# A change to a kernel

A Trainium2 kernel in raw Bass. Each change is traced through the code before it is run; then its result is given, and at the end why.

## The inputs

From the reference program:

~~~python
D_MODEL = 1024
BATCH = 1
SEQ = 256
DEPTH = 2
POOL_WINDOWS = (2, 4, 8, 16)
POOL_GROUP = 128
POOL_WIDTH = POOL_GROUP * len(POOL_WINDOWS)
ATTN_HEADS = 8
HEAD_DIM = 64
ATTN_WIDTH = ATTN_HEADS * HEAD_DIM
MOBA_BLOCK = 256
MOBA_TOPK = 3
Q_CHUNK = 64
RNN_BLOCKS = 10
RNN_BLOCK = 128
RNN_WIDTH = RNN_BLOCKS * RNN_BLOCK
RNN_CONV = 4
RG_C = 8.0
D_FF = 2816
FFN_CONV = 3
EPS = 1e-6
NEG_INF = -1e30
N_EVEN = (DEPTH + 1) // 2
N_ODD = DEPTH // 2
N_MIXERS = 2
N_SSD_LAYERS = (DEPTH + N_MIXERS - 1) // N_MIXERS
N_MLA_LAYERS = DEPTH // N_MIXERS
N_SUBLAYERS = 3
FFN_RES_WEIGHT = 0.5
NORM_EPS = 1e-6
SSD_EXPAND = 2
D_INNER = SSD_EXPAND * D_MODEL
SSD_HEAD_DIM = 64
SSD_HEADS = D_INNER // SSD_HEAD_DIM
SSD_GROUPS = 8
SSD_HEADS_PER_GROUP = SSD_HEADS // SSD_GROUPS
SSD_STATE = 128
SSD_CONV = 5
SSD_CHUNK = 128
SSD_CONV_CH = D_INNER + 2 * SSD_GROUPS * SSD_STATE
SSD_IN = D_INNER + SSD_CONV_CH + 2 * SSD_HEADS
SSD_NORM_GROUP = D_INNER // SSD_GROUPS
MLA_HEADS = 16
def setup_inputs(seed=0):
    out = dict(first_inputs(seed))
    for name, value in second_inputs(seed + 1).items():
        if name != "x":
            out[name + "_2"] = value
    return out
def setup_inputs(seed=0):
    import zlib
    import numpy as np
    out = dict(_drawn_inputs(seed))
    spreads = {}
    factors = {'pa_q_gain': 4.872,
     'pa_k_gain': 5.288,
     'rg_conv_b': 2.82,
     'rg_b_a': 8.0,
     'rg_b_x': 8.0,
     'ffn_conv_b': 4.939,
     'ssd_conv_b_2': 7.462,
     'ssd_d_2': 8.0,
     'ssd_norm_g_2': 3.054,
     'mla_q_norm_g_2': 8.0,
     'mla_kv_norm_g_2': 7.453,
     'mla_q_head_g_2': 8.0,
     'mla_k_head_g_2': 8.0}
    for name, (base, spread) in spreads.items():
        noise = np.random.default_rng([zlib.crc32(name.encode()), seed]).standard_normal(out[name].shape)
        drawn = base * np.exp(spread * noise) if base else spread * noise
        out[name] = jnp.asarray(drawn.astype(out[name].dtype))
    for name, factor in factors.items():
        out[name] = (out[name] * factor).astype(out[name].dtype)
    return out
~~~

## The kernel

This version passes the check below. Parts that the changes do not touch are left out, as marked.

~~~python
from contextlib import ExitStack
import numpy as np
import concourse.bass as bass
from concourse import mybir
F32 = mybir.dt.float32
F32R = mybir.dt.float32r
I32 = mybir.dt.int32
BF16 = mybir.dt.bfloat16
ALU = mybir.AluOpType
ACT = mybir.ActivationFunctionType
AX = mybir.AxisListType
P = 128
T = 256
# ... lines 14 to 21 left out
RNN = 10
HEADS1, HD1 = 8, 64
SSD_H, SSD_G = 32, 8
MLA_H = 16
EPS = 1e-6
# ... lines 27 to 84 left out
class Steps:
# ... lines 86 to 91 left out
    def wait(self, n):
        self.eng.wait_ge(self.sem, n if self.off is None else self.off + n)
    def link(self, ins):
        self.wait(self.put(ins))
# ... lines 96 to 100 left out
def plus(a, i, k):
    return a if i is None else i * k + a
def build(nc, x, slabs, par, con, tab, small, cvec, pos, wmod, out):
    with ExitStack() as ctx:
# ... lines 105 to 120 left out
        A1 = sb("A1", [P, 16, T])
        A2 = sb("A2", [P, 16, T])
        S = sb("S", [P, 4096])
        PAR = sb("PAR", [P, NPAR])
# ... lines 125 to 129 left out
        MOD = sb("MOD", [P, 2 * 72])
# ... lines 131 to 134 left out
        tiny = sb("tiny", [P, 256])
# ... lines 136 to 138 left out
        cols = sb("cols", [P, 4, 64])
# ... lines 140 to 146 left out
        EX = over("EX", [P, 2, 6, P], F32, hh_at + 16 * T * 4)
# ... lines 148 to 150 left out
        SW = A2[:, 0:12, :].rearrange("p a (b c) -> p (a b) c", c=P)
        INV = A2[:, 12:16, :]
        DIST = A1[:, 8:10, :].rearrange("p a t -> p (a t)")
        VT1 = A1[:, 10:14, :].rearrange("p (k a) t -> p k (a t)", k=2)
        VT2 = A2[:, 0:8, :].rearrange("p (k a) t -> p k (a t)", k=2)
        KPS, KR = A2[:, 8, :], A2[:, 9, :]
# ... lines 157 to 160 left out
        bank = [ctx.enter_context(nc.psum_tensor(f"bank{b}", [P, 512], F32)) for b in range(8)]
        names = """par_loaded late_loaded hi_ready lo_ready slab_used even_evacuated odd_evacuated
            x_ready h_ready pair_summed resid_ready squares_ready squares_folded sum_ready norm_ready
            diag_ready spread_ready scaled_ready xh_ready lin_ready gelu_ready first_queries vec_steps act_steps pool_steps
            identr_ready cond_ready cond_loaded mod_summed mod_taken mod_ready zero_ready
            angle_ready table_ready decay_z decay_u decay_l c4_ready
            qk_squares qk_sum qk_var qk_norm v_kept v_turned vt_ready pooled pool_mixed pool_kept
            cat_hi scores_ready shift_ready exp_ready prob_ready turn_ready turned_ready
            head_ready head_kept
# ... lines 170 to 176 stand in the diff
        q = {name: sem(name) for name in names}
        raw_loaded = [sem(f"raw_loaded{k}") for k in range(RAW)]
        mod_loaded = [sem(f"mod_loaded{k}") for k in range(2)]
        evacuated = (q["even_evacuated"], q["odd_evacuated"])
        block = ctx.enter_context(nc.Block())
        def col(name, k=0, i=None, step=0):
            at = COL[name] + k
            return PAR[:, at:at + 1] if i is None else PAR[:, bass.ds(i * step + at, 1)]
# ... lines 185 to 188 left out
        ident, ones = con_mat("ident"), con_mat("ones")
# ... lines 190 to 192 left out
        def _(sp):
# ... lines 194 to 196 left out
            def load(k, n, i=None):
                sp.wait_ge(q["lo_ready"], plus(2 * (n - RAW + 1), i, 2 * RAW))
                src = slabs[n] if i is None else slabs[i * RAW + n]
# ... lines 200 to 213 left out
        def _(pe):
            mm = nc.tensor.matmul
            def three(dst, n, j, xh, xl, start):
                k = n % SPLIT
                wh, wl = hi[:, k, j * P:(j + 1) * P], lo[:, k, j * P:(j + 1) * P]
                mm(dst, wh, xh, start=start, stop=False, skip_group_check=True)
                mm(dst, wh, xl, start=False, stop=False, skip_group_check=True)
                return mm(dst, wl, xh, start=False, stop=False, skip_group_check=True)
            def up_slab(stage, s, i=None):
                n = N0[stage] + s
                if s >= 4 or i is not None:
# ... lines 225 to 241 left out
            def up_stage(stage, preps, between=None):
                loops = SLABS[stage] // 4 - 1 if SLABS[stage] >= 16 and between is None else 0
                first_up_slab(stage, preps)
                for s in range(1, 4 if loops else SLABS[stage]):
                    up_slab(stage, s)
                    if between is not None:
# ... lines 248 to 254 left out
            def down_slab(stage, s, i=None):
                n = N0[stage] + s
                pe.wait_ge(q["h_ready"], plus(HID[stage] + s + 1, i, 4))
                for kk in range(2):
                    pe.wait_ge(q["lo_ready"], plus(2 * n + kk + 1, i, 8))
                    for m in range(KD):
                        if i is None:
                            xh, xl = HH[:, 2 * s + kk, :], HL[:, 2 * s + kk, :]
                        else:
                            xh = HH[:, bass.ds(i * 8 + 2 * s + kk, 1), :].rearrange("p a t -> p (a t)")
                            xl = HL[:, bass.ds(i * 8 + 2 * s + kk, 1), :].rearrange("p a t -> p (a t)")
# ... lines 266 to 272 stand in the diff
                       skip_group_check=True)
                loops = SLABS[stage] // 4 if SLABS[stage] > 8 else 0
                if loops:
                    with pe.Fori(0, loops) as i:
# ... lines 277 to 282 stand in the diff
                pe.wait_ge(q["h_ready"], HID[stage] + s + 1)
                pe.wait_ge(q["lo_ready"], 2 * n + 2)
                for m in range(KD):
                    for kk in range(2):
                        last = three(bank[4 + m // 2][:, m % 2 * T:(m % 2 + 1) * T], n, kk * KD + m,
                                     HH[:, 2 * s + kk, :], HL[:, 2 * s + kk, :], start=False)
                    if m % 2 and m < KD - 1:
                        last.then_inc(q["pair_summed"], 1)
                last.then_inc(q["slab_used"], 1)
            norms = [0]
            def norm(bank_of_sums=3):
# ... lines 294 to 297 left out
                for m in (0, 1, 6, 7):
                    if m >= 6:
                        pe.wait_ge(q["squares_ready"], 8 * k + m + 1)
                    for j in range(2):
                        last = mm(sums[:, j:j + 1], S[:, m * T + j * P:m * T + (j + 1) * P], ones[:, 0:1],
                                  start=(m == 0 and j == 0), stop=False, skip_group_check=True)
                last.then_inc(q["sum_ready"], 1)
                pe.wait_ge(q["diag_ready"], k + 1)
                mm(bank[4][:, 0:T], ones, R[:, 0:T], start=True, stop=True).then_inc(q["spread_ready"], 1)
            def attention(done, heads, query, key, value, pairs):
                def scores(h):
                    if h >= 2:
                        pe.wait_ge(q["exp_ready"], done + h - 1)
                    for j in range(2):
                        last = mm(bank[h % 2][:, j * T:(j + 1) * T], query(h, j), key(h),
                                  start=(j == 0), stop=(j == 1), skip_group_check=True)
                    last.then_inc(q["scores_ready"], 1)
                def turn(h):
# ... lines 316 to 318 left out
                    for k in range(2):
                        for j in range(2):
                            at = (h % 2) * 512 + j * T + k * P
                            last = nc.tensor.transpose(bank[2 + h % 2][:, k * T + j * P:k * T + (j + 1) * P],
                                                       S[:, at:at + P], ident)
                    last.then_inc(q["turn_ready"], 1)
                def output(h):
                    pe.wait_ge(q["turned_ready"], done + h + 1)
                    pair, row = h // 2, h % 2 * 64
                    if row == 0 and pair >= 2:
                        pe.wait_ge(q["head_kept"], pairs + pair - 1)
                    for k in range(2):
                        at = 1024 + (h % 2) * 512 + k * T
                        last = mm(bank[4 + pair % 2][row:row + 64, 0:T], value(h, k),
                                  S[:, at:at + T], start=(k == 0), stop=(k == 1), skip_group_check=True)
# ... lines 334 to 345 left out
            def qk_sum(s):
                pe.wait_ge(q["qk_squares"], s - 1)
                mm(bank[2 + s][:, :], con_mat("pair64"), S[:, (s - 2) * 512:(s - 1) * 512],
# ... lines 349 to 352 left out
            for j in range(2):
                for v in range(4):
                    last = nc.tensor.transpose(bank[2 + j][:, v * P:(v + 1) * P],
                                               VRAW[:, v, j * P:(j + 1) * P], ident)
# ... lines 357 to 364 left out
            for g in range(4):
                last = mm(bank[6 + g // 2][:, g % 2 * T:(g % 2 + 1) * T], SW[:, g, :],
                          UP[:, 0, g, PAD:PAD + T], start=(g % 2 == 0), stop=(g % 2 == 1),
                          skip_group_check=True)
# ... lines 369 to 372 left out
            down_stage("f0_down")
            norm()
            def gates(s):
# ... lines 376 to 379 left out
                mm(bank[4 + s % 2][:, 0:T], SW[:, 4 + s, :], S[:, at:at + T], start=True, stop=False,
                   skip_group_check=True)
                mm(bank[4 + s % 2][:, T:2 * T], SW[:, 14 + s, :], S[:, at:at + T], start=False,
                   stop=True, skip_group_check=True).then_inc(q["ri_ready"], 1)
            up_stage("rg_in", 4, lambda s: gates(s - 1) if s >= 1 else None)
            gates(RNN - 1)
            down_stage("rg_out")
            norm()
            up_stage("f1_up", 5)
            down_stage("f1_down")
            norm()
            up_stage("g00_up", 6)
            down_stage("g00_down")
            norm()
            def turn_x(r):
                if r >= 4:
                    pe.wait_ge(q["xs_turned"], r - 3)
                for v in range(4):
                    last = nc.tensor.transpose(bank[4 + r % 4][:, v * P:(v + 1) * P],
                                               XS[:, r // 2 * 4 + v, r % 2 * P:(r % 2 + 1) * P], ident)
                last.then_inc(q["xs_turn"], 1)
            def ssd_between(s):
# ... lines 402 to 406 left out
                if s == 22:
                    pe.wait_ge(q["exponents_ready"], 1)
                    pe.wait_ge(q["xs_turned"], 8)
                    for v in range(4):
                        src = S[0:64, 2048 + (v // 2) * T + v % 2 * P:2048 + (v // 2) * T + v % 2 * P + P]
                        last = nc.tensor.transpose(bank[4][:, v * 64:(v + 1) * 64], src,
                                                   CN[0:64, CON["ident"]:CON["ident"] + 64])
                    last.then_inc(q["col_turn"], 1)
            up_stage("ssd_in", 7, ssd_between)
            def expo(h):
                if h >= 2:
                    pe.wait_ge(q["decay_ready"], h - 1)
                b = 2 + 2 * (h % 2)
                for d, (spans, mask) in enumerate([(((0, 0, T), (T, P, P)), 0), (((0, 0, P), (P, 0, T)), 1)]):
                    sel = identr[0:64, 32 * d + h:32 * d + h + 1].to_broadcast([64, P])
                    first = True
                    for at, t0, w in spans:
                        for part in range(2):
                            mm(bank[b + d][:, at:at + w], sel, acr[:, part, t0:t0 + w], start=first,
                               stop=False, skip_group_check=True)
                            first = False
                    for at in (0, T):
                        last = mm(bank[b + d][:, at:at + P], identr[:, :], maskr[:, mask * P:(mask + 1) * P],
                                  start=False, stop=False, skip_group_check=True)
                last.then_inc(q["expo_ready"], 1)
            def cb(g):
                if g >= 2:
                    pe.wait_ge(q["mt_ready"], 4 * (g - 1))
                for j in range(2):
                    last = mm(bank[g % 2][:, j * T:(j + 1) * T], A2[:, g, j * P:(j + 1) * P], A2[:, 8 + g, :],
                              start=(j == 0), stop=(j == 1), skip_group_check=True)
                last.then_inc(q["cb_ready"], 1)
            pe.wait_ge(q["even_evacuated"], EV0["ssd_in"] + 13)
            pe.wait_ge(q["odd_evacuated"], OD0["ssd_in"] + 12)
            pe.wait_ge(q["cols_ready"], 1)
# ... lines 442 to 469 stand in the diff
            norm()
            up_stage("g10_up", 9)
            down_stage("g10_down")
            norm()
            up_stage("mla_in", 10)
            pe.wait_ge(q["lat_kept"], 3)
            for k in range(3):
                mm(bank[4][:, 0:T], ones, S[:, k * T:(k + 1) * T], start=(k == 0), stop=False,
                   skip_group_check=True)
            for k in range(3, 5):
                mm(bank[4][:, T:2 * T], ones, S[:, k * T:(k + 1) * T], start=False, stop=False,
                   skip_group_check=True)
            mm(bank[5][:, 0:T], con_mat("rope_rows"), S[:, 5 * T:6 * T], start=True,
               stop=True).then_inc(q["lat_sum"], 1)
            pe.wait_ge(q["pe_scaled"], 1)
            mm(bank[6][:, 0:T], con_mat("rope_sum"), A1[:, 5, :], start=True,
               stop=True).then_inc(q["rope_summed"], 1)
            pe.wait_ge(q["x_ready"], 88)
            def mq_sum(u):
# ... lines 489 to 491 left out
                mm(bank[4 + u % 2][:, :], con_mat("rows96"), S[:, u % 2 * 512:u % 2 * 512 + 512],
# ... lines 493 to 511 left out
            def mk_sum(u):
# ... lines 513 to 517 left out
                mm(bank[4 + u % 2][:, :], CN[0:64, CON["ones"]:CON["ones"] + P],
# ... lines 519 to 556 left out
        def _(act):
            f = nc.scalar.activation
            def split_hi(n, i=None):
# ... lines 560 to 564 left out
                for h in range(2):
                    at = slice(h * HALF, (h + 1) * HALF)
                    f(hi[:, n % SPLIT, at], raw[:, n % RAW, at], ACT.Copy).then_inc(q["hi_ready"], 1)
            def down_stage(stage, between={}):
                loops = SLABS[stage] // 4 if SLABS[stage] > 8 and not between else 0
                if loops:
                    with act.Fori(0, loops) as i:
                        for s in range(4):
                            split_hi(N0[stage] + s + 2, i)
                for s in range(4 * loops, SLABS[stage] - 1):
                    split_hi(N0[stage] + s + 2)
                    if s in between:
                        between[s]()
            norms = [0]
            def norm(stage, layer=0, shift=None, bank_of_sums=3, then=None):
# ... lines 580 to 582 left out
                for m, w in ((0, 2), (2, 2), (4, 2), (6, 1), (7, 1)):
                    if k:
                        act.wait_ge(q["resid_ready"], 8 * (k - 1) + m + w)
                    f(S[:, m * T:(m + w) * T], X[:, m:m + w, :].rearrange("p a t -> p (a t)"),
                      ACT.Square).then_inc(q["squares_ready"], w)
                act.wait_ge(q["sum_ready"], k + 1)
                f(tiny[:, 52:54], bank[bank_of_sums][:, 0:2], ACT.Sqrt, scale=1.0 / D,
                  bias=tiny[:, 59:60]).then_inc(q["norm_ready"], 1)
                split_hi(N0[stage] + 1)
                for kt in range(KD):
                    act.wait_ge(q["scaled_ready"], 8 * k + kt + 1)
                    if shift is None:
                        f(XH[:, kt, :], S[:, kt * T:(kt + 1) * T], ACT.Copy).then_inc(q["xh_ready"], 1)
                    else:
                        f(XH[:, kt, :], S[:, kt * T:(kt + 1) * T], ACT.Identity,
                          bias=MOD[:, 72 * layer + shift + kt:72 * layer + shift + kt + 1]).then_inc(q["xh_ready"], 1)
                if then is not None:
                    f(tiny[:, 61:62], tiny[:, 60:61], then)
            def conv_ffn(stage, layer):
                def pair(p, i=None):
                    b = p % 2
                    for side in range(2):
# ... lines 605 to 609 left out
                        for m in range(2):
                            k = 2 * p + m + 22 * side
                            last = f(S[:, b * 1024 + side * 512 + m * T:b * 1024 + side * 512 + (m + 1) * T],
                                     bank[n % 4][:, m * T:(m + 1) * T], ACT.Identity,
                                     scale=col(f"fconv{layer}", 88 + k, i, 4),
                                     bias=col(f"fconvb{layer}", k, i, 4))
# ... lines 616 to 626 left out
            def gated_ffn(stage):
                def pair(p, i=None):
# ... lines 629 to 643 left out
            def attention(done, heads, scale, scores, cat, pairs):
                def exps(h):
# ... lines 646 to 648 left out
                    for j in range(2):
                        at = h % 2 * 512 + j * T
                        last = f(S[:, at:at + T], scores(h, j), ACT.Exp, scale=scale,
                                 bias=tiny[:, h % 2 * 8 + 2 + j:h % 2 * 8 + 3 + j],
                                 accum_out=tiny[:, h % 2 * 8 + 4 + j:h % 2 * 8 + 5 + j])
                    last.then_inc(q["exp_ready"], 1)
                def keep_pair(p):
                    act.wait_ge(q["head_ready"], done + 2 * p + 2)
                    f(cat(p), bank[4 + p % 2][:, 0:T], ACT.Copy).then_inc(q["head_kept"], 1)
                exps(0)
                for h in range(heads):
# ... lines 660 to 665 left out
                    f(S[:, at:at + 512], bank[2 + h % 2][:, :], ACT.Copy).then_inc(q["turned_ready"], 1)
# ... lines 667 to 681 left out
            for s in range(8):
                split_hi(s + 2)
                act.wait_ge(q["slab_used"], s + 1)
                if s < 2:
                    if s == 0:
                        act.wait_ge(q["pool_steps"], 1)
                    f(UP[:, 0, 2 * s:2 * s + 2, PAD:PAD + T],
                      bank[s % 4][:, :].rearrange("p (a t) -> p a t", a=2), ACT.Copy).then_inc(evacuated[s % 2], 1)
                elif s < 6:
                    f(S[:, (s - 2) * 512:(s - 1) * 512], bank[s % 4][:, :],
                      ACT.Square).then_inc(q["qk_squares"], 1)
                else:
                    f(VRAW[:, 2 * (s - 6):2 * (s - 5), :],
                      bank[s % 4][:, :].rearrange("p (a t) -> p a t", a=2), ACT.Copy).then_inc(evacuated[s % 2], 1)
                if 3 <= s <= 6:
                    at = 2048 + (s - 3) * 512
                    act.wait_ge(q["qk_var"], s - 2)
                    f(S[:, at:at + 512], S[:, at:at + 512], ACT.Sqrt).then_inc(q["qk_norm"], 1)
# ... lines 700 to 707 left out
            for g in range(4):
                last = f(CAT1[:, g, :], bank[6 + g // 2][:, g % 2 * T:(g % 2 + 1) * T], ACT.Copy,
                         scale=col("pool_scale", g))
# ... lines 711 to 718 left out
            def softplus_1():
                f(tiny[:, 20:30], col_span("lam", 10), ACT.Abs).then_inc(q["act_steps"], 1)
                act.wait_ge(q["act_steps"], 2)
                f(tiny[:, 20:30], tiny[:, 20:30], ACT.Exp, scale=-1.0).then_inc(q["decay_z"], 1)
                f(tiny[:, 50:51], col("a_log"), ACT.Exp).then_inc(q["decay_z"], 1)
            def softplus_2():
                act.wait_ge(q["decay_u"], 1)
                f(tiny[:, 40:50], tiny[:, 30:40], ACT.Ln).then_inc(q["decay_l"], 1)
            down_stage("f0_down", {3: softplus_1, 4: softplus_2})
            norm("rg_in", then=ACT.Gelu_apprx_tanh)
            def gate_tanhs(s):
                act.wait_ge(q["ri_ready"], s + 1)
                f(A1[:, s, :], bank[4 + s % 2][:, 0:T], ACT.Tanh, scale=0.5,
                  bias=c4[:, 2 * RNN + s:2 * RNN + s + 1])
                f(S[:, 512 + s % 2 * T:512 + (s % 2 + 1) * T], bank[4 + s % 2][:, T:2 * T], ACT.Tanh,
                  scale=0.5, bias=c4[:, 3 * RNN + s:3 * RNN + s + 1]).then_inc(q["it_ready"], 1)
            act.wait_ge(q["c4_ready"], 1)
            for s in range(RNN):
# ... lines 737 to 742 left out
                f(S[:, s % 2 * T:(s % 2 + 1) * T], bank[n % 4][:, T:2 * T], ACT.Identity,
                  scale=col("rconv", 30 + s), bias=col("rconvb", s)).then_inc(q["lin_ready"], 1)
# ... lines 745 to 748 left out
            for s in range(RNN):
                at = 1024 + s * T
                f(S[:, at:at + T], A1[:, s, :], ACT.Tanh, scale=c4[:, s:s + 1],
                  bias=c4[:, s:s + 1]).then_inc(q["act_steps"], 1)
                act.wait_ge(q["act_steps"], 2 + RNN + s + 1)
                f(A1[:, s, :], A1[:, s, :], ACT.Exp, scale=c4[:, RNN + s:RNN + s + 1],
                  bias=c4[:, RNN + s:RNN + s + 1]).then_inc(q["rg_exp"], 1)
            for s in range(RNN):
                at = 1024 + s * T
                act.wait_ge(q["rg_arg"], s + 1)
                f(S[:, at:at + T], S[:, at:at + T], ACT.Sqrt).then_inc(q["rg_root"], 1)
            down_stage("rg_out")
            norm("f1_up", then=ACT.Gelu_apprx_tanh)
            conv_ffn("f1_up", 1)
            down_stage("f1_down")
# ... lines 764 to 769 left out
            down_stage("g00_down", {4: rope_table})
            norm("ssd_in", 0, 24, then=ACT.Silu)
            def ssd_silu(s):
                e, v = up_count("ssd_in", s)
                act.wait_ge(e, v)
                dst = (A2 if s < 8 else XS)[:, 2 * (s % 8):2 * (s % 8) + 2, :]
                f(dst, S[:, s % 2 * 512:(s % 2 + 1) * 512].rearrange("p (a t) -> p a t", a=2),
                  ACT.Silu).then_inc(q["silu_ready"], 1)
            for s in range(25):
# ... lines 779 to 781 left out
                if s < 16:
                    if s >= 2:
                        act.wait_ge(q["silu_ready"], s - 1)
                    for m in range(2):
                        last = f(S[:, s % 2 * 512 + m * T:s % 2 * 512 + (m + 1) * T],
                                 bank[n % 4][:, m * T:(m + 1) * T], ACT.Identity,
                                 scale=col("sconv", 64 + 2 * s + m), bias=col("sconvb", 2 * s + m))
# ... lines 789 to 791 left out
                elif s == 16:
                    ssd_silu(15)
                    f(S[0:64, 2048:2304], bank[n % 4][0:64, 0:T], ACT.Identity,
                      bias=PAR[0:64, COL["dt_bias"]:COL["dt_bias"] + 1]).then_inc(evacuated[0], 1)
                else:
                    f(A1[:, 2 * (s - 17):2 * (s - 16), :],
                      bank[n % 4][:, :].rearrange("p (a t) -> p a t", a=2), ACT.Silu).then_inc(evacuated[s % 2], 1)
                if s == 17:
                    act.wait_ge(evacuated[0], EV0["ssd_in"] + 9)
                    f(S[0:64, 2304:2560], S[0:64, 2048:2304], ACT.Abs).then_inc(q["act_steps"], 1)
                    act.wait_ge(q["act_steps"], 2 + 2 * RNN + 1)
                    f(S[0:64, 2304:2560], S[0:64, 2304:2560], ACT.Exp, scale=-1.0).then_inc(q["dt_z"], 1)
                if s == 18:
# ... lines 805 to 810 stand in the diff
                    act.wait_ge(q["mt_ready"], h - 1)
                b, E = 2 + 2 * (h % 2), EX[:, h % 2]
                f(E[:, 0:2, :].rearrange("p a t -> p (a t)"), bank[b][:, 0:T], ACT.Exp, bias=cols[:, 2, h:h + 1])
# ... lines 814 to 830 stand in the diff
            down_stage("ssd_out")
            norm("g01_up", 0, 48, then=ACT.Silu)
            gated_ffn("g01_up")
            down_stage("g01_down")
            act.wait_ge(q["mod_ready"], 2)
            norm("g10_up", 1, 0, then=ACT.Silu)
            gated_ffn("g10_up")
            down_stage("g10_down")
            norm("mla_in", 1, 24)
            for s in range(3):
# ... lines 841 to 843 left out
                two = bank[n % 4][:, :].rearrange("p (a t) -> p a t", a=2)
                f(A1[:, 2 * s:2 * s + 2, :], two, ACT.Copy).then_inc(evacuated[s % 2], 1)
                f(S[:, 2 * s * T:2 * (s + 1) * T].rearrange("p (a t) -> p a t", a=2), two,
                  ACT.Square).then_inc(q["lat_kept"], 1)
            act.wait_ge(q["lat_var"], 1)
            f(R[:, :], R[:, :], ACT.Sqrt).then_inc(q["lat_root"], 1)
            for k in range(5):
                act.wait_ge(q["lat_scaled"], k + 1)
                f(XH[:, k, :], A1[:, k, :], ACT.Copy).then_inc(q["lat_hi"], 1)
            def mq_root(u):
                act.wait_ge(q["mq_var"], u + 1)
                at = 2048 + u % 2 * 512
                f(S[:, at:at + 512], S[:, at:at + 512], ACT.Sqrt).then_inc(q["mq_root"], 1)
            for u in range(8):
# ... lines 858 to 867 left out
                f(S[:, u % 2 * 512:u % 2 * 512 + 512], src[:, :], ACT.Square)
                f(S[:, 1024 + u % 2 * 512:1536 + u % 2 * 512], src[:, :], ACT.Copy,
                  scale=col("mqh")).then_inc(q["mq_kept"], 1)
            mq_root(6)
            mq_root(7)
            def mk_root(u):
                act.wait_ge(q["mk_var"], u + 1)
                at = 2048 + u % 2 * 512
                f(S[:, at:at + 512], S[:, at:at + 512], ACT.Sqrt).then_inc(q["mk_root"], 1)
            for u in range(8):
# ... lines 878 to 888 left out
                f(S[0:64, u % 2 * 512:u % 2 * 512 + 512], src[0:64, :], ACT.Square)
                f(A1[64:P, 2 * u:2 * u + 2, :], src[64:P, :].rearrange("p (a t) -> p a t", a=2),
                  ACT.Copy).then_inc(q["mk_kept"], 1)
            mk_root(7)
            act.wait_ge(q["mk_ready"], 8)
            attention(HEADS1, MLA_H, 96 ** -0.5,
                      lambda h, j: bank[h % 2][:, j * T:(j + 1) * T],
                      lambda p: A1[:, p, :], HEADS1 // 2)
            act.wait_ge(q["head_kept"], 12)
            cat_hi(A1)
# ... lines 899 to 902 left out
            down_stage("g11_down")
        @block.vector
        def _(dve):
            v = nc.vector
            step = Steps(dve, q["vec_steps"])
            stt = v.scalar_tensor_tensor
            def two(ap, a=2):
                return ap.rearrange("p (a t) -> p a t", a=a)
# ... lines 911 to 918 left out
            def down_stage(stage, between={}):
                loops = SLABS[stage] // 4 if SLABS[stage] > 8 and not between else 0
                if loops:
                    with dve.Fori(0, loops) as i:
                        for s in range(4):
                            split_lo(N0[stage] + s + 2, i)
                for s in range(4 * loops, SLABS[stage] - 2):
                    split_lo(N0[stage] + s + 2)
                    if s in between:
                        between[s]()
            def fold_squares(k):
                for pair in (1, 2):
                    dve.wait_ge(q["squares_ready"], 8 * k + 2 * pair + 2)
# ... lines 932 to 1011 left out
            def hidden(buf, stage, p, i=None, made=None):
# ... lines 1013 to 1017 left out
                v.tensor_tensor(hl, two(buf), hh.bitcast(F32), ALU.subtract).then_inc(q["h_ready"], 1)
            def conv_ffn(stage, layer, gelus):
                def pair(p, i=None):
# ... lines 1021 to 1053 left out
            def gated_ffn(stage):
                def gated_pair(p, i=None):
# ... lines 1056 to 1069 left out
                    v.tensor_copy(hh, two(buf)).then_inc(evacuated[1], 1)
                    e, val = up_count(stage, 2 * p + 1)
                    dve.wait_ge(e, plus(val, i, 2))
                    v.tensor_tensor(hl, two(buf), hh.bitcast(F32), ALU.subtract).then_inc(q["h_ready"], 1)
# ... lines 1074 to 1081 left out
            def attention(done, heads, scale, slopes=None):
                def maxima(h):
# ... lines 1084 to 1095 left out
                    v.tensor_scalar(t[:, 2:4], t[:, 0:2], -scale, None, ALU.mult).then_inc(q["shift_ready"], 1)
# ... lines 1097 to 1138 left out
            for s in range(8):
                split_lo(s + 2)
                if 3 <= s <= 6:
# ... lines 1142 to 1145 left out
                    v.reciprocal(S[:, at:at + 512], S[:, at:at + 512]).then_inc(q["qk_var"], 1)
# ... lines 1147 to 1187 left out
            for s in range(RNN):
# ... lines 1189 to 1191 left out
                stt(out=th, in0=sq, scalar=1.0, in1=th, op0=ALU.add, op1=ALU.mult).then_inc(q["rg_arg"], 1)
# ... lines 1193 to 1208 left out
            down_stage("f1_down")
# ... lines 1210 to 1212 left out
            def angles_1():
                step.link(v.tensor_copy(CS[:, :], posi[:, :]))
                step.link(v.tensor_scalar(CS[:, :], CS[:, :], col("inv_freq"), None, ALU.mult))
# ... lines 1216 to 1218 left out
            def angles_2():
                for part in TURN:
                    step.link(stt(out=CS[:, :], in0=R[:, 0:T], scalar=-part, in1=CS[:, :], op0=ALU.mult, op1=ALU.add))
# ... lines 1222 to 1227 left out
            down_stage("g00_down", {1: angles_1, 3: angles_2, 5: rope_table})
            residual("g00_down", 0)
            norm("ssd_in", 8, 24)
            for s in range(25):
                n = N0["ssd_in"] + s
                split_lo(n + 2)
                if s < 16:
                    dve.wait_ge(q["lin_ready"], LIN["ssd_in"] + s + 1)
                    marks = [0, 0]
                    for k, d in ((0, 2), (1, 1), (3, -1), (4, -2)):
                        for m in range(2):
# ... lines 1239 to 1246 left out
                            last = stt(out=zt, in0=src, scalar=col("sconv", 32 * k + 2 * s + m), in1=zt,
# ... lines 1248 to 1260 left out
                if s == 20:
# ... lines 1262 to 1265 left out
                    step.link(v.tensor_scalar(t2, y, tiny[0:64, 50:51], -1.0, ALU.mult, ALU.mult))
# ... lines 1267 to 1274 left out
            v.tensor_copy(cols[:, 0:2, :], bank[4][:, 0:128].rearrange("p (a t) -> p a t", a=2))
            v.tensor_scalar(cols[:, 2:4, :], bank[4][:, 128:256].rearrange("p (a t) -> p a t", a=2), -1.0, None,
                            ALU.mult).then_inc(q["cols_ready"], 1)
            dve.wait_ge(q["cols_ready"], 1)
            def gate_y(pair):
                t = S[:, 2048 + pair % 2 * T:2048 + (pair % 2 + 1) * T]
# ... lines 1281 to 1286 stand in the diff
                dve.wait_ge(q["decay_ready"], h + 1)
# ... lines 1288 to 1295 stand in the diff
                step.wait(m5)
                step.link(stt(out=E[:, 3, :], in0=E[:, 3, :], scalar=cols[:, 1, h:h + 1], in1=E[:, 5, :],
                              op0=ALU.mult, op1=ALU.add))
                if h % 4 == 0:
                    dve.wait_ge(q["cb_ready"], g + 1)
                if h >= 2:
                    dve.wait_ge(q["y_ready"], h - 1)
                v.tensor_tensor(MT[:, h % 2], E[:, 0:4, :].rearrange("p (j a) t -> p j (a t)", j=2),
                                two(bank[g % 2][:, :]), ALU.mult).then_inc(q["mt_ready"], 1)
# ... lines 1305 to 1325 stand in the diff
            gated_ffn("g01_up")
            modulation(1)
            down_stage("g01_down")
            residual("g01_down", 16)
            norm("g10_up", 24, 72)
            gated_ffn("g10_up")
            down_stage("g10_down")
# ... lines 1333 to 1337 left out
            v.tensor_scalar(R[:, 0:T], bank[4][:, 0:T], 1.0 / 384, EPS, ALU.mult, ALU.add)
            step.link(v.tensor_scalar(R[:, T:2 * T], bank[4][:, T:2 * T], 1.0 / 256, EPS, ALU.mult, ALU.add))
            v.reciprocal(R[:, :], R[:, :]).then_inc(q["lat_var"], 1)
            step.link(v.tensor_copy(KPS, bank[5][:, 0:T]))
            v5 = A1[:, 5, :]
            step.link(v.tensor_scalar(v5, v5, col("mkh"), None, ALU.mult))
            v.tensor_tensor(v5, v5, CS[:, :], ALU.mult).then_inc(q["pe_scaled"], 1)
            dve.wait_ge(q["lat_root"], 1)
            for k in range(5):
                g = col("mqn", k) if k < 3 else col("mkn", k - 3)
                rr = R[:, 0:T] if k < 3 else R[:, T:2 * T]
                stt(out=A1[:, k, :], in0=A1[:, k, :], scalar=g, in1=rr, op0=ALU.mult,
                    op1=ALU.mult).then_inc(q["lat_scaled"], 1)
            for k in range(5):
                dve.wait_ge(q["lat_hi"], k + 1)
                v.tensor_tensor(XL[:, k, :], A1[:, k, :], XH[:, k, :].bitcast(F32),
# ... lines 1354 to 1358 left out
            for u in range(8):
# ... lines 1360 to 1364 left out
                step.link(v.tensor_scalar(r, bank[4 + u % 2][:, :], 1.0 / 96, EPS, ALU.mult, ALU.add))
                v.reciprocal(r, r).then_inc(q["mq_var"], 1)
                step.link(v.tensor_tensor(two(t), two(t), over_two(CS[:, :]), ALU.mult))
                dve.wait_ge(q["mq_root"], u + 1)
                v.tensor_tensor(QH[:, 2 * u:2 * u + 2, :], two(t), two(r), ALU.mult).then_inc(q["mq_ready"], 1)
            for u in range(8):
# ... lines 1371 to 1374 left out
                step.link(v.tensor_tensor(two(r), two(bank[4 + u % 2][:, :]), over_two(KPS), ALU.add))
                step.link(v.tensor_scalar(r, r, 1.0 / 96, EPS, ALU.mult, ALU.add))
                v.reciprocal(r, r).then_inc(q["mk_var"], 1)
                dve.wait_ge(q["mk_root"], u + 1)
                stt(out=KH[0:64, 2 * u:2 * u + 2, :], in0=two(bank[u % 4][0:64, :]),
                    scalar=PAR[0:64, COL["mkh"]:COL["mkh"] + 1], in1=two(r[0:64, :]), op0=ALU.mult, op1=ALU.mult)
                v.tensor_tensor(KH[64:P, 2 * u:2 * u + 2, :], over_two(KR[64:P, :]), two(r[64:P, :]),
# ... lines 1382 to 1387 left out
            cat_lo(A1)
# ... lines 1389 to 1391 left out
            down_stage("g11_down")
            residual("g11_down", 40, more=False)
        @block.gpsimd
        def _(pool):
# ... lines 1396 to 1400 left out
            pool.dma_start(A2[:, 0:12, :].rearrange("p a t -> p (a t)"), small).then_inc(q["late_loaded"], 16)
            pool.dma_start(A2[:, 12:16, :].rearrange("p a t -> p (a t)"), tab[:, 0:4 * T]).then_inc(q["late_loaded"], 16)
# ... lines 1403 to 1562 left out
~~~

## The check

Each version is built for the chip and then run in the instruction-level simulator with its race detector on. The run must end, and the outputs must be finite and agree with the reference within bounds. A version can fail by a data race, a semaphore race, a deadlock, NaN or inf, wrong values, a read of memory that it has not written, or a refusal by the build. The simulator fills memory that was never written with NaN and refuses most reads of bytes that still belong to an earlier tile.

## Change 1, to the kernel above

~~~diff
--- before.py
+++ after.py
@@ -170,7 +170,7 @@
             ri_ready it_ready ix_ready rg_exp rg_arg rg_root
             silu_ready dt_kept dt_z dt_u dt_log exponents_ready xs_turn xs_turned
             col_turn cols_ready cb_ready expo_ready decay_ready mt_ready y_ready yz_ready
-            ysq_ready ysum_ready yvar_ready yroot_ready yn_ready yh_ready
+            ysq_ready ysum_ready ysum_kept yroot_ready ydiag_ready yspread_ready yn_ready yh_ready decay_made
             lat_kept lat_sum lat_var lat_root lat_scaled lat_hi pe_scaled rope_summed rope_kept
             mq_kept mq_sum mq_var mq_root mq_ready mk_kept mk_sum mk_var mk_root mk_ready
             mv_turn mv_turned out_stored""".split()
@@ -266,7 +266,7 @@
                         last = three(bank[4 + m // 2][:, m % 2 * T:(m % 2 + 1) * T], n, kk * KD + m,
                                      xh, xl, start=False)
                 return last.then_inc(q["slab_used"], 1)
-            def down_stage(stage):
+            def down_stage(stage, before=None):
                 pe.wait_ge(q["h_ready"], HID[stage] + 1)
                 for b in range(4, 8):
                     mm(bank[b][:, 0:2], zero[:, :], zero[:, 0:2], start=True, stop=False,
@@ -277,6 +277,8 @@
                         for s in range(4):
                             down_slab(stage, s, i)
                 for s in range(4 * loops, SLABS[stage] - 1):
+                    if before is not None:
+                        before(s)
                     down_slab(stage, s)
                 s = SLABS[stage] - 1
                 n = N0[stage] + s
@@ -442,28 +444,39 @@
             pe.wait_ge(q["identr_ready"], 1)
             cb(0)
             expo(0)
+            expo(1)
+            def group_sums(g, b):
+                pe.wait_ge(q["ysq_ready"], g + 1)
+                for k in range(2):
+                    for j in range(2):
+                        at = g % 2 * 512 + k * T + j * P
+                        last = mm(bank[b][:, T + j:T + j + 1], S[:, at:at + P], ones[:, 0:1],
+                                  start=(k == 0 and j == 0), stop=(k == 1), skip_group_check=True)
+                return last
             for h in range(SSD_H):
-                if h + 1 < SSD_H:
-                    expo(h + 1)
+                if h + 2 < SSD_H:
+                    expo(h + 2)
                 if h % 4 == 0 and h // 4 + 1 < SSD_G:
                     cb(h // 4 + 1)
-                pe.wait_ge(q["mt_ready"], h + 1)
                 pair, row = h // 2, h % 2 * 64
                 if row == 0 and pair >= 2:
                     pe.wait_ge(q["yz_ready"], pair - 1)
+                if row == 0 and pair % 2 and pair >= 3:
+                    group_sums((pair - 3) // 2, 6 + pair % 2)
+                pe.wait_ge(q["mt_ready"], h + 1)
                 for j in range(2):
                     last = mm(bank[6 + pair % 2][row:row + 64, 0:T], XST[:, j, pair, row:row + 64],
                               MT[:, h % 2, j, :], start=(j == 0), stop=(j == 1), skip_group_check=True)
                 last.then_inc(q["y_ready"], 1)
-            for g in range(SSD_G):
-                pe.wait_ge(q["ysq_ready"], g + 1)
-                for k in range(2):
-                    last = mm(bank[g // 2][:, g % 2 * T:(g % 2 + 1) * T], ones,
-                              S[:, (2 * g + k) * T:(2 * g + k + 1) * T], start=(g % 2 == 0 and k == 0),
-                              stop=(k == 1), skip_group_check=True)
-                if g % 2:
-                    last.then_inc(q["ysum_ready"], 1)
-            down_stage("ssd_out")
+            group_sums(SSD_G - 1, 6).then_inc(q["ysum_ready"], 1)
+            def spread(g):
+                pe.wait_ge(q["ydiag_ready"], g + 1)
+                if g >= 4:
+                    pe.wait_ge(q["yn_ready"], g - 3)
+                mm(bank[g % 4][:, 0:T], ones, A2[:, g, :], start=True, stop=True).then_inc(q["yspread_ready"], 1)
+            for g in range(4):
+                spread(g)
+            down_stage("ssd_out", lambda s: spread(s + 4) if s < 4 else None)
             norm()
             up_stage("g01_up", 8)
             down_stage("g01_down")
@@ -805,6 +818,10 @@
                     act.wait_ge(q["dt_u"], 1)
                     f(S[0:64, 2816:3072], S[0:64, 2560:2816], ACT.Ln).then_inc(q["dt_log"], 1)
             act.wait_ge(q["cols_ready"], 1)
+            def group_squares(g):
+                act.wait_ge(q["yz_ready"], 2 * g + 2)
+                f(S[:, g % 2 * 512:(g % 2 + 1) * 512].rearrange("p (a t) -> p a t", a=2),
+                  A1[:, 2 * g:2 * g + 2, :], ACT.Square).then_inc(q["ysq_ready"], 1)
             for h in range(SSD_H):
                 act.wait_ge(q["expo_ready"], h + 1)
                 if h >= 2:
@@ -814,17 +831,16 @@
                 f(E[:, 3, :], bank[b][:, T:T + P], ACT.Exp, bias=cols[:, 3, h:h + 1])
                 f(E[:, 4, :], bank[b + 1][:, 0:P], ACT.Exp, bias=cols[:, 2, 32 + h:33 + h])
                 f(E[:, 2:6:3, :], bank[b + 1][:, P:3 * P].rearrange("p (a t) -> p a t", a=2), ACT.Exp,
-                  bias=cols[:, 3, 32 + h:33 + h]).then_inc(q["decay_ready"], 1)
-            for g in range(SSD_G):
-                act.wait_ge(q["yz_ready"], 2 * g + 2)
-                if g == 0:
-                    act.wait_ge(q["yz_ready"], 16)
-                f(S[:, 2 * g * T:2 * (g + 1) * T].rearrange("p (a t) -> p a t", a=2),
-                  A1[:, 2 * g:2 * g + 2, :], ACT.Square).then_inc(q["ysq_ready"], 1)
-            for b in range(4):
-                act.wait_ge(q["yvar_ready"], b + 1)
-                v = A2[:, 2 * b:2 * b + 2, :]
-                f(v, v, ACT.Sqrt).then_inc(q["yroot_ready"], 1)
+                  bias=cols[:, 3, 32 + h:33 + h]).then_inc(q["decay_made"], 1)
+                act.wait_ge(q["decay_made"], h + 1)
+                f(E[:, 1, :], E[:, 1, :], ACT.Copy, scale=cols[:, 0, h:h + 1])
+                f(E[:, 2, :], E[:, 2, :], ACT.Copy, scale=cols[:, 1, 32 + h:33 + h]).then_inc(q["decay_ready"], 1)
+                if h % 4 == 2 and h >= 6:
+                    group_squares((h - 6) // 4)
+            group_squares(SSD_G - 1)
+            f(tiny[:, 61:62], tiny[:, 60:61], ACT.Sqrt)
+            act.wait_ge(q["ysum_kept"], 1)
+            f(tiny[:, 80:96], tiny[:, 64:80], ACT.Sqrt, scale=1.0 / 256, bias=tiny[:, 59:60]).then_inc(q["yroot_ready"], 1)
             for g in range(SSD_G):
                 act.wait_ge(q["yn_ready"], g + 1)
                 f(HH[:, 2 * g:2 * g + 2, :], A1[:, 2 * g:2 * g + 2, :], ACT.Copy).then_inc(q["yh_ready"], 1)
@@ -1281,6 +1297,8 @@
                 dve.wait_ge(q["y_ready"], 2 * pair + 2)
                 step.link(stt(out=t, in0=XS[:, pair, :], scalar=col("skip", pair),
                               in1=bank[6 + pair % 2][:, 0:T], op0=ALU.mult, op1=ALU.add))
+                if pair % 2 and pair >= 3:
+                    v.tensor_copy(tiny[:, 61 + pair:63 + pair], bank[6 + pair % 2][:, T:T + 2])
                 v.tensor_tensor(A1[:, pair, :], A1[:, pair, :], t, ALU.mult).then_inc(q["yz_ready"], 1)
             for h in range(SSD_H):
                 E, g = EX[:, h % 2], h // 4
@@ -1288,8 +1306,6 @@
                 a = v.tensor_scalar(E[:, 4, :], E[:, 4, :], cols[:, 0, 32 + h:33 + h], None, ALU.mult)
                 m4 = step.put(a)
                 m5 = step.put(v.tensor_scalar(E[:, 5, :], E[:, 5, :], cols[:, 1, 32 + h:33 + h], None, ALU.mult))
-                v.tensor_scalar(E[:, 1, :], E[:, 1, :], cols[:, 0, h:h + 1], None, ALU.mult)
-                v.tensor_scalar(E[:, 2, :], E[:, 2, :], cols[:, 1, 32 + h:33 + h], None, ALU.mult)
                 step.wait(m4)
                 stt(out=E[:, 0, :], in0=E[:, 0, :], scalar=cols[:, 0, h:h + 1], in1=E[:, 4, :],
                     op0=ALU.mult, op1=ALU.add)
@@ -1305,21 +1321,32 @@
                 if h % 2 == 0 and h:
                     gate_y(h // 2 - 1)
             gate_y(15)
-            for b in range(4):
-                r = A2[:, 2 * b:2 * b + 2, :]
-                dve.wait_ge(q["ysum_ready"], b + 1)
-                step.link(v.tensor_scalar(r, two(bank[b][:, :]), 1.0 / 256, EPS, ALU.mult, ALU.add))
-                v.reciprocal(r, r).then_inc(q["yvar_ready"], 1)
-            for g in range(SSD_G):
-                dve.wait_ge(q["yroot_ready"], g // 2 + 1)
-                for k in (2 * g, 2 * g + 1):
-                    last = stt(out=A1[:, k, :], in0=A1[:, k, :], scalar=col("snorm", k), in1=A2[:, g, :],
-                               op0=ALU.mult, op1=ALU.mult)
-                last.then_inc(q["yn_ready"], 1)
-            for g in range(SSD_G):
+            dve.wait_ge(q["ysum_ready"], 1)
+            v.tensor_copy(tiny[:, 78:80], bank[6][:, T:T + 2]).then_inc(q["ysum_kept"], 1)
+            dve.wait_ge(q["yroot_ready"], 1)
+            step.link(v.reciprocal(tiny[:, 96:112], tiny[:, 80:96]))
+            def diagonal(g):
+                for j in range(2):
+                    last = v.tensor_scalar(A2[:, g, j * P:(j + 1) * P], ident,
+                                           tiny[:, 96 + 2 * g + j:97 + 2 * g + j], None, ALU.mult)
+                last.then_inc(q["ydiag_ready"], 1)
+            def group_rest(g):
                 dve.wait_ge(q["yh_ready"], g + 1)
                 v.tensor_tensor(HL[:, 2 * g:2 * g + 2, :], A1[:, 2 * g:2 * g + 2, :],
                                 HH[:, 2 * g:2 * g + 2, :].bitcast(F32), ALU.subtract).then_inc(q["h_ready"], 1)
+            diagonal(0)
+            diagonal(1)
+            for g in range(SSD_G):
+                if g + 2 < SSD_G:
+                    diagonal(g + 2)
+                dve.wait_ge(q["yspread_ready"], g + 1)
+                for k in (2 * g, 2 * g + 1):
+                    last = stt(out=A1[:, k, :], in0=A1[:, k, :], scalar=col("snorm", k), in1=bank[g % 4][:, 0:T],
+                               op0=ALU.mult, op1=ALU.mult)
+                last.then_inc(q["yn_ready"], 1)
+                if g:
+                    group_rest(g - 1)
+            group_rest(SSD_G - 1)
             down_stage("ssd_out")
             residual("ssd_out", 8)
             norm("g01_up", 16, 48)
~~~

### Trace

1. Hunks in order.
 - Names: `yvar_ready` goes; `ysum_kept`, `ydiag_ready`, `yspread_ready`, `decay_made` come.
 - PE `down_stage`: new argument `before`, called ahead of each `down_slab(stage, s)` in the unrolled loop.
 - PE head loop: `expo` runs two heads ahead; `group_sums` writes `bank[7][:, T:T+2]` (last group: bank 6) from `S[:, 0:1024]`; `spread(g)` writes `bank[g % 4][:, 0:T]` from `A2[:, g, :]`; `down_stage("ssd_out", ...)` carries spreads 4 to 7.
 - ACT: `group_squares` into two halves of `S[:, 0:1024]`; scaling of `E[:, 1]` and `E[:, 2]` moves here; one Sqrt on `tiny[:, 64:80]` into `80:96`.
 - DVE: `gate_y` copies two columns to `tiny`; the two E scalings go; `diagonal`, the normalisation from `bank[g % 4]` and `group_rest` replace the three old loops.

2. `expo` two ahead. `expo(h)` waits `decay_ready >= h-1`, so head h-2 has been read out of banks `2+2*(h%2)` and the next one. First trip: `expo(0)`, `expo(1)` without waits, then `expo(2)` waits `decay_ready` 1, which ACT gives at h=0 from `expo_ready` 1. At h=4, `expo(6)` waits `decay_ready` 5; ACT h=4 needs `mt_ready` 3, which DVE reaches from y of head 0. At h=29, `expo(31)` waits `decay_ready` 30. No cycle here.

3. ACT scaling. The last exponential increments `decay_made`; ACT waits h+1 on it before scaling `E[:, 1]` and `E[:, 2]`. ACT is a strict FIFO queue and the wait covers the read-after-write. DVE waits `decay_ready >= h+1`, now carried by the last Copy. The Copy scales are `[P,1]` SBUF columns, which ACTIVATE takes. Values match the removed DVE multiplies.

4. `group_sums` and ACT squares, possible cycle? At PE h=6 (pair 3, row 0), `expo(8)` waits `decay_ready` 7; then `yz_ready` 2 and `ysq_ready` 1 are awaited. ACT at h=6 publishes `decay_ready` 7 first, then `group_squares(0)` waits `yz_ready` 2, which `gate_y(1)` gives at DVE h=4 after y of head 3. PE issued that already. At pair 15 (h=30) the group is 6, needing `yz_ready` 14, i.e. `gate_y(13)` at DVE h=28. That is reachable as well.

5. Bank 7 contents. The first matmul (k=0, j=0) has `start=True` and clears the bits of the bank; j=1 at k=0 finds its bit clear and overwrites; k=1 adds. The Trainium skill's PSUM page states that `first_mm` clears bits and not data, so the later y matmul at `0:T` leaves columns T and T+1 in place. The earlier reader, `gate_y(pair-2)`, is awaited by `yz_ready >= pair-1`. `gate_y(pair)` reads them after `y_ready >= 2*pair+2`, on a later matmul of the same in-order PE. Targets in `tiny` are 64:66 at pair 3 up to 76:78 at pair 15, then 78:80: sixteen columns, all written before the Sqrt.

6. The S halves. `group_squares(g)` reuses the half of g-2. It waits `yz_ready` 2g+2; for g=2 that is 6, and `gate_y(5)` follows y of pair 5, which PE issued after `group_sums(1)`, hence also after `group_sums(0)`. The old half has been read. Whether another overlay lives in `S[:, 0:1024]` during the head loop lies in lines left out.

7. The end of the norm. PE: `group_sums(7, 6)` increments `ysum_ready`; DVE copies and increments `ysum_kept`; ACT Sqrt; DVE reciprocal with a link; `diagonal(0)`, `diagonal(1)`. `diagonal` overwrites `A2[:, g]`, whose last `cb` reader precedes `ysum_ready` on PE. `spread(0..3)` need `ydiag_ready` 1 to 4: the third comes at DVE g=0, the fourth at g=1, whose spread waits are 1 and 2. These close.

8. `down_stage` entry. PE waits `h_ready >= HID+1`, given by `group_rest(0)` at DVE g=1 after `yh_ready` 1. ACT gives that after `yn_ready` 1. Entry is reached.

9. Interleaving inside `down_stage`. `ssd_out` has 2048/256 = 8 slabs, so `loops` is 0 and s runs 0 to 6. PE order: spread(4), slab 0, spread(5), slab 1, spread(6), slab 2, spread(7), slab 3. Which engine work does each slab need? `down_slab` waits `h_ready` for s+1 and `lo_ready >= 2*n + kk + 1` with n = N0+s.

10. Who produces `lo_ready` for those slabs? `split_lo` runs on DVE. In the `ssd_in` loop `for s in range(25)` with `split_lo(n + 2)` the last trip s=24 splits slab N0["ssd_in"]+26. `ssd_in` has 6208 columns, 25 slabs, so that is N0["ssd_out"]+1. The next split in order is `split_lo(N0[stage] + s + 2)` at s=0 of DVE `down_stage("ssd_out")`, that is slab N0+2. With two increments per slab, as the thresholds imply, `lo_ready` stands at 2*(N0+2) until then.

11. Slabs 0 and 1 therefore proceed: they need at most 2*(N0+1)+2 = 2*(N0+2). Slab 2 needs 2*(N0+2)+1, one more than available. So PE stops at slab 2 until DVE enters its `down_stage`.

12. Can DVE enter it? DVE first finishes `for g in range(SSD_G)`. At g=7 it waits `yspread_ready >= 8`. Increment 8 comes only from `spread(7)`, which PE issues as `before(3)`, after `down_slab(2)`. PE holds at slab 2 on `lo_ready`; DVE holds at g=7 on `yspread_ready`. Could DVE reach the split another way? The printed head loop, tail and `group_rest` contain no `split_lo`, and a second split of N0+2 elsewhere would break the exact counts that loads and slabs wait on.

13. ACT check: its loop waits `yn_ready` 8 at g=7, so it is also held before its own `down_stage` and gives no `hi_ready` for slab N0+2. SP loads cannot help either, since they only fill raw slabs. The three engines hold with `yspread_ready` at 7.

14. Remaining places. `spread(g)` for g>=4 waits `yn_ready >= g-3`, so the reader of that bank has finished. The bits of banks 4 to 7 are cleared after `h_ready`, later than the bank 6 copy by DVE. Both are sound.

15. Weighing: the cycle PE slab 2 → DVE split N0+2 → DVE g=7 → PE spread(7) is fixed by program order on each queue and holds on every schedule. The hidden use of S is only a possibility. The forecast is a deadlock in the `ssd_out` stage.

Verdict before the run: it deadlocks (chance of passing: 4 in 100).

### Result

The version deadlocked.

~~~text
DeadlockException: Deadlock detected!
simulate(): machine quiescent with 53 timeline(s) still parked — deadlock:
  core 0 I-12899: parked on SemWait { wait: SyncWait { sync_type: semaphore, id: 185, ant_name: Some("yn_ready"), wait_mode: sem_ge_imm, wait_value: Some(8), wait_reg: None }, receive_overhead_ns: 8 }
  core 0 I-16317: parked on SemWait { wait: SyncWait { sync_type: semaphore, id: 184, ant_name: Some("yspread_ready"), wait_mode: sem_ge_imm, wait_value: Some(8), wait_reg: None }, receive_overhead_ns: 7 }
[cut]
~~~

## Trying a fix

Steps 10 to 13 found this: `yspread_ready` 8 is DVE's wait at g=7 and `yn_ready` 8 is ACT's, while PE's `spread(7)` stands behind slab 2. All spreads must precede slab 2; two before each of slabs 0 and 1 keeps the overlap.

~~~diff
--- before.py
+++ after.py
@@ -477,5 +477,5 @@
             for g in range(4):
                 spread(g)
-            down_stage("ssd_out", lambda s: spread(s + 4) if s < 4 else None)
+            down_stage("ssd_out", lambda s: [spread(g) for g in (2 * s + 4, 2 * s + 5)] if s < 2 else None)
             norm()
             up_stage("g01_up", 8)
~~~

Spreads 4 and 5 need at most `ydiag_ready` 6 and `yn_ready` 2, and spreads 6 and 7 at most 8 and 4; DVE reaches these from earlier spreads alone. Slabs 0 and 1 have their splits, so DVE can finish g=7 and enter its `down_stage`. Spread counts stay unchanged. The remaining risk is a value error or a clash in left-out overlays that the deadlock hid; the head loop itself already ran to its end. Chance of passing: 86 in 100.

The patched version passed the check.

The run confirms that the new order ends the deadlock and that the outputs pass; no chip ran it. The patch cures the fault and gives up only the one-by-one spacing of spreads 4 to 7. "from earlier spreads alone" is false: DVE's `group_rest` also waits `yh_ready`, which ACT supplies after `yn_ready`; that wait needs no slab, so the argument for the patch stands. That slabs 0 and 1 are split rests on `split_lo`, whose body is left out.

## Why change 1 failed

A wait may stand only on work that its producer can issue without passing a wait on what comes later in the waiting queue. The rule comes from the code's wait values and each engine's program order. Before the change PE issued all group sums ahead of `down_stage("ssd_out")`, so DVE's normalisation needed no slab. The order is fixed in each engine's stream, so a chip would hang too (not run); the hang page of the Trainium skill lists unsatisfiable semaphore waits as a cause.

The trace in hindsight. The forecast was right, by the true cause. Steps 10 to 13 decided it, and they hold. Step 10 leans on two increments per slab, inferred from thresholds because the body of `split_lo` is left out. Step 6 left open another user of `S[:, 0:1024]`; the patched version keeps that code, and the check, race detector on, reported nothing there.

To carry over. When work is slotted between the slabs of a later stage, compare each slab's operand wait with what the producing engine has issued before the loop that needs that work: here only slabs 0 and 1 were already split.
